# A change to a kernel

A Trainium2 kernel in raw Bass. Each change is traced through the code before it is run; then its result is given, and at the end why.

## The inputs

From the reference program:

~~~python
D_MODEL = 2048
BATCH = 1
SEQ = 256
DEPTH = 1
DEC_BATCH = 8
DEC_SEQ = 1
PAST_LEN = 2048
PAGE_SIZE = 128
A_GROUPS = 8
A_GROUP_DIM = D_MODEL // 16
A_WIDTH = A_GROUPS * A_GROUP_DIM
CHUNK = 128
B_HEADS = 8
B_HEAD_K = 128
B_HEAD_V = D_MODEL // 16
B_KW = B_HEADS * B_HEAD_K
B_VW = B_HEADS * B_HEAD_V
HGRN_CHUNK = 64
N_EXPERTS = 16
N_EXPERT_GROUPS = 4
EXPERTS_PER_GROUP = N_EXPERTS // N_EXPERT_GROUPS
TOP_K = 2
D_FF = D_MODEL // 2
ALPHA = (2.0 * DEPTH) ** 0.25
BETA = (8.0 * DEPTH) ** -0.25
LN_EPS = 1e-5
IN_COLS = 2 * A_WIDTH + 2 * B_KW + 2 * B_VW + 2 * D_MODEL
kernel_name = "hybrid_sgu_hgrn2_grouped_moe_deepnorm_step"
_drawn_inputs = setup_inputs
def setup_inputs(seed: int = 0) -> dict:
    key = jax.random.key(seed)
    ks = jax.random.split(key, 24)
    f32 = jnp.float32
    def nrm(k, shape, scale):
        return scale * jax.random.normal(k, shape, f32)
    return {
        "x_prompt": nrm(ks[0], (BATCH, SEQ, D_MODEL), 1.0),
        "x_sample": nrm(ks[1], (DEC_BATCH, DEC_SEQ, D_MODEL), 1.0),
        "state_hgrn": nrm(ks[2], (DEPTH, DEC_BATCH, B_HEADS, B_HEAD_K, B_HEAD_V), 0.5),
        "w_in": nrm(ks[3], (DEPTH, D_MODEL, IN_COLS), D_MODEL ** -0.5),
        "sgu_ln_g": 1.0 + nrm(ks[4], (DEPTH, A_WIDTH), 0.02),
        "sgu_ln_b": nrm(ks[5], (DEPTH, A_WIDTH), 0.02),
        "w_s": nrm(ks[6], (DEPTH, A_GROUPS, CHUNK, CHUNK), CHUNK ** -0.5),
        "b_s": 1.0 + nrm(ks[7], (DEPTH, A_GROUPS, CHUNK), 0.1),
        "lb_logits": nrm(ks[8], (DEPTH, B_KW), 0.5),
        "hgrn_norm_g": 1.0 + nrm(ks[9], (DEPTH, B_VW), 0.02),
        "w_out_a": nrm(ks[10], (DEPTH, A_WIDTH, D_MODEL), BETA * A_WIDTH ** -0.5),
        "w_out_b": nrm(ks[11], (DEPTH, B_VW, D_MODEL), BETA * B_VW ** -0.5),
        "w_o": nrm(ks[12], (DEPTH, D_MODEL, D_MODEL), BETA * D_MODEL ** -0.5),
        "ln1_g": 1.0 + nrm(ks[13], (DEPTH, D_MODEL), 0.02),
        "ln1_b": nrm(ks[14], (DEPTH, D_MODEL), 0.02),
        "router_w": nrm(ks[15], (D_MODEL, N_EXPERTS), D_MODEL ** -0.5),
        "router_b": nrm(ks[16], (N_EXPERTS,), 0.01),
        "w_gate": nrm(ks[17], (DEPTH, N_EXPERTS, D_MODEL, D_FF), D_MODEL ** -0.5),
        "w_up": nrm(ks[18], (DEPTH, N_EXPERTS, D_MODEL, D_FF), D_MODEL ** -0.5),
        "w_down": nrm(ks[19], (DEPTH, N_EXPERTS, D_FF, D_MODEL), BETA * D_FF ** -0.5),
        "ln2_g": 1.0 + nrm(ks[20], (DEPTH, D_MODEL), 0.02),
        "ln2_b": nrm(ks[21], (DEPTH, D_MODEL), 0.02),
    }
def setup_inputs(seed=0):
    import zlib
    import numpy as np
    out = dict(_drawn_inputs(seed))
    spreads = {}
    factors = {'sgu_ln_g': 22.142,
     'sgu_ln_b': 21.312,
     'hgrn_norm_g': 23.339,
     'ln2_g': 23.55,
     'ln2_b': 22.71,
     'router_b': 2.805,
     'b_s': 4.107}
    for name, (base, spread) in spreads.items():
        noise = np.random.default_rng([zlib.crc32(name.encode()), seed]).standard_normal(out[name].shape)
        drawn = base * np.exp(spread * noise) if base else spread * noise
        out[name] = __import__('jax').numpy.asarray(drawn.astype(out[name].dtype))
    for name, factor in factors.items():
        out[name] = (out[name] * factor).astype(out[name].dtype)
    return out
~~~

## The kernel

This version passes the check below. Parts that the changes do not touch are left out, as marked.

~~~python
from contextlib import ExitStack
import numpy as np
import concourse.bass as bass
from concourse import mybir
F32 = mybir.dt.float32
F32R = mybir.dt.float32r
I32 = mybir.dt.int32
ALU = mybir.AluOpType
ACT = mybir.ActivationFunctionType
AX = mybir.AxisListType
P = 128
D = 2048
NP_ = 256
NS = 8
T = NP_ + NS
KD = D // P
H = 8
W = H * P
FF = D // 2
E = 16
EG = 4
# ... lines 22 to 25 left out
NPAIR = E // 2
# ... lines 27 to 29 left out
SLOT = 4096
# ... lines 31 to 37 left out
QW = KD * P
UNITS = 24
# ... lines 40 to 45 stand in the diff
WARM_UP = 15
CUTS = (0, 2, 4, 6, 8, 10, 13, 16)
CHUNKS = len(CUTS) - 1
KEEP_WARM = 20
FIRST = 3
BLK = 32
# ... lines 52 to 62 left out
def build(nc, x_t, w_in, ws_t, w00, b_s, lng, lnb, lbl, normg, state, woa, wob, wo, ln1g, ln1b, rw, rb,
          wg, wu, wd, ln2g, ln2b, y, st_p, st_s, v_s):
    with ExitStack() as ctx:
        def sem(name):
            return ctx.enter_context(nc.semaphore(name))
        HT = H * T
# ... lines 69 to 82 left out
        reg_pk, pk_b = place("reg_pk", [P, 2 * HT])
        reg_qg, qg_b = place("reg_qg", [P, 2 * HT])
        def ring_slot(s):
            return low[:, s, :] if s < 4 else high[:, s - 4, :]
        def by_block(slot):
            return slot.rearrange("p (k n) -> p k n", k=8)
        def slot_of(m):
            return m % 8
# ... lines 91 to 159 left out
        def by_row(rows, tt, c):
            return x1[rows, tt, 1024 * (c // 2):1024 * (c // 2) + 1024].rearrange("t (w p) -> t w p", w=8)[:, :, 64 * (c % 2):64 * (c % 2) + 64]
        def natural(tt, rows, c):
# ... lines 163 to 168 stand in the diff
        ln2_rows = reg_pk[:, KD * P:KD * P + 512]
        pick_swap = reg_pk[:, KD * P + 512:KD * P + 512 + 2 * P + 32]
        ln2q = low[:, 3, 0:1024].rearrange("p (a c) -> p a c", c=512)
        acc = reg_qg[:, 0:2 * D].rearrange("p (a c) -> p a c", c=D)
        xtf = xt[:, :, :].rearrange("p k t -> p (k t)")
        hid = xtf[:, 0:512]
# ... lines 175 to 177 left out
        hidt = xtf[:, 512:1024].rearrange("p (j f s) -> p j f s", j=4, f=2)
        ob = xtf[:, 1024:1024 + D]
        once = {7: xtf[:, 0:SLOT], 9: reg_qg[:, 0:SLOT]}
        shift_rows = xtf[:, 0:2 * P]
        acc_s = xtf[:, 1024 + D:1536 + D]
        pick_t = xtf[:, 1536 + D:1536 + D + 2 * P + 32]
# ... lines 184 to 190 stand in the diff
            a = at[0]
# ... lines 192 to 198 left out
        stat = take(90).rearrange("p (a n s) -> p a n s", a=3, s=6)
        mv = take(3 * 4).rearrange("p (a s) -> p a s", s=4)
        nm = take(3)
# ... lines 202 to 230 left out
        logit, ex, top2, sel, rank, chosen, mask2 = (t3() for _ in range(7))
# ... lines 232 to 237 left out
        more, number, which, wtmp = (rtake(4 * E).rearrange("p (e b) -> p e b", b=4) for _ in range(4))
# ... lines 239 to 254 left out
        psum = [ctx.enter_context(nc.psum_tensor(f"bank{b}", [P, 512], F32)) for b in range(8)]
        x_in = [sem(f"x_in{q}") for q in range(CHUNKS - 1)]; side_in = sem("side_in"); par_in = sem("par_in"); ws_ready = sem("ws_ready"); ln1_in = sem("ln1_in"); router_in = sem("router_in")
        landed = [sem(f"landed{s}") for s in range(8)]; both_landed = x_in[1:5]
        w_used = sem("w_used"); once_in = {7: sem("once_in7"), 9: sem("once_in9")}
# ... lines 259 to 274 left out
        o_sq = sem("o_sq"); n_mm = sem("n_mm"); n_std = sem("n_std")
        upper_free = sem("upper_free"); outs = sem("outs"); vs_out = sem("vs_out")
        h_tr = sem("h_tr"); h_ev = sem("h_ev"); l_var = sem("l_var"); l_std = sem("l_std"); l_shift = sem("l_shift"); x1_ready = sem("x1_ready"); res_mm = sem("res_mm"); res_ev = sem("res_ev")
        rw_ready = sem("rw_ready"); sums_mm = sem("sums_mm"); sums_ready = sem("sums_ready"); raw_mm = sem("raw_mm"); raw_ev = sem("raw_ev"); lg_mm = sem("lg_mm"); r_max = sem("r_max"); r_exp = sem("r_exp")
        sel_ready = sem("sel_ready"); rank_mm = sem("rank_mm"); count_mm = sem("count_mm"); plan_ready = sem("plan_ready")
        picked = sem("picked"); g_mm = sem("g_mm"); g_ev = sem("g_ev")
# ... lines 281 to 287 stand in the diff
        LEVEL_AT = [I0 + 4, V0 + 1, V0 + 5, V0 + 10, V0 + 15, V0 + 18, V0 + 21, V0 + 24]
# ... lines 289 to 299 left out
        def _(sp):
# ... lines 301 to 307 left out
            def weights(experts, m):
                at_col = SLOT * (UNIT_ORDER[m][2] % 2)
                return two_units(experts, m)[:, at_col:at_col + SLOT]
# ... lines 311 to 337 left out
            sp.wait_ge(raw_mm, 1)
            once_unit(7)
            once_unit(9)
            def expert_pair(i, experts, first=False, last=False):
                for m in range(ONCE, SINGLES) if first else ():
                    back = 10 if m < ONCE + 7 else 9 if m < ONCE + 8 else 8
# ... lines 344 to 353 stand in the diff
                    src = wd[experts[1], :, 512 * q:512 * q + 512].rearrange("(k p) n -> p k n", p=P)
                    if m < UNITS - 1:
                        sp.dma_start(by_block(ring_slot(s)), src).then_inc(landed[s], 16)
                    else:
                        sp.dma_start(by_block(ring_slot(s))[:, 0:4, :], src[:, 0:4, :]).then_inc(landed[s], 16)
                        sp.dma_start(by_block(ring_slot(s))[:, 4:8, :], src[:, 4:8, :]).then_inc(half_in, 16)
# ... lines 360 to 362 left out
            expert_pair(NPAIR - 1, (E - 2, E - 1), last=True)
            sp.wait_ge(plan_ready, 1)
# ... lines 365 to 371 stand in the diff
                    expert_pair(j + NPAIR, (e0, e1))
            sp.wait_ge(w_used, pairs * UNITS + ((NPAIR - 1) * UNITS + W_FREE + 20))
# ... lines 374 to 394 stand in the diff
            def link(ins):
                n[0] += 1
                ins.then_inc(pool_chain, 1)
                pool.wait_ge(pool_chain, n[0])
            link(pool.memset(ident[:, :], 0.0))
            link(pool.affine_select(out=ident[:, :], in_=ident[:, :], compare_op=ALU.not_equal, fill=1.0, base=0,
                                    pattern=[[-1, P]], channel_multiplier=1))
            pool.memset(eps, EPS)
            link(pool.memset(mask[:, :, :], 0.0))
            pool.affine_select(out=mask[:, 0, :], in_=mask[:, 0, :], compare_op=ALU.not_equal, fill=1.0, base=0,
                               pattern=[[-1, P]], channel_multiplier=1)
# ... lines 406 to 478 left out
            pool.wait_ge(gemm, N_IN + N_OUT + KD)
# ... lines 480 to 491 stand in the diff
                    pool.dma_start(ln2_rows[32 * c + a:32 * c + a + 1, :], par[512 * c:512 * c + 512].unsqueeze(0)).then_inc(rows_in, 16)
            pool.wait_ge(outs, 16)
            pool.wait_ge(vs_out, 16)
            for a in range(4):
                pool.wait_ge(s_out[a], 16 * 2)
        @block.tensor
        def _(pe):
# ... lines 499 to 732 left out
            def fill(times, bank=psum[1]):
                for _ in range(times):
                    pe.matmul(bank[:, 0:P], ones[:, :], ones[:, :], start=True, stop=True)
# ... lines 736 to 762 left out
            def gather(p, parts):
                pe.wait_ge(picked, p + 1)
# ... lines 765 to 771 stand in the diff
                if first and m < SINGLES:
                    s = first_slot(m) if m < ONCE else refill_slot(m)
# ... lines 774 to 790 stand in the diff
                        mm = pe.matmul(psum[2 * a + part][64 * half:64 * half + 64, :], xg[:, k, CAP * a:CAP * a + CAP],
                                       wt[:, kk, 512 * half:512 * half + 512], start=(k == 0), stop=(k == KD - 1))
                mm.then_inc(w_used, 1)
# ... lines 794 to 808 left out
            def expert(i, a, gathered=True, last=False, first=False, own=False):
                if gathered and a == 0:
                    pe.wait_ge(g_ev, i * 4 + 6)
                for part in range(2):
                    for q in range(2 if a == 1 and part == 0 else 0, 4):
                        if not gathered and part == 0:
                            if q == 0:
                                pe.wait_ge(x1_ready, 3)
                                gather_part(0, 0)
# ... lines 818 to 826 stand in the diff
                        if last and a == 0 and part == 0:
                            residual(q)
            def pick_transposed(i, first=False, last=False):
# ... lines 830 to 841 left out
            def scatter_first(i, done):
                if done == 1:
# ... lines 844 to 846 left out
                    for nn in range(4):
                        half, cols = nn % 2, slice(512 * (nn // 2), 512 * (nn // 2) + 512)
                        rows = slice(64 * half, 64 * half + 64)
                        mm = pe.matmul(psum[6 + half][32 * nn:32 * nn + 32, :], (pick_t, pick_swap)[half][rows, 2 * P:2 * P + 32], ob[rows, cols], start=True, stop=True)
                        if nn >= 2:
                            mm.then_inc(early_mm, 1)
                elif 2 <= done < 6:
                    tt, two = divmod(done - 2, 2)
                    pe.wait_ge(early_ev, 2 * (done - 2) + 1)
# ... lines 856 to 865 stand in the diff
                    pe.wait_ge(res_ev, 4)
                pe.wait_ge(hid_ev, i * 2 + (a + 1))
                pe.wait_ge(ob_act, i * 2 + (a + 1))
                pe.wait_ge(ob_dve, i * 2 + (a + 1))
                for q in range(4):
                    wt = unit(i, UNIT_ORDER.index((a, 2, q)), first, own).rearrange("p (k n) -> p k n", k=2)
                    for kk in range(2):
                        k = 2 * q + kk
                        for nn in range(4):
# ... lines 875 to 902 stand in the diff
                            pe.wait_ge(half_in, 32)
                        for half in range(2):
                            mm = pe.matmul(psum[4 + c % 2][64 * half:64 * half + 64, 0:256], hidt[:, k % 4, k // 4, :],
# ... lines 906 to 908 left out
                    mm.then_inc(w_used, 1)
                scatter_last(i, 3)
# ... lines 911 to 925 stand in the diff
                    pe.wait_ge(sc_ev, i * N_SC + 2 * c)
                for tt in range(2):
                    for half, chosen in enumerate((pick_swap, pick_t)):
                        rows = slice(64 * half, 64 * half + 64)
                        mm = pe.matmul(psum[6 + half][:, 256 * tt:256 * tt + 256], chosen[rows, P * tt:P * tt + P], ob[rows, 256 * c:256 * c + 256], start=True, stop=True)
                        if tt:
                            mm.then_inc(sc_mm, 1)
            def scatter(i):
                pe.wait_ge(ob_act, i * 2 + 3)
                pe.wait_ge(ob_dve, i * 2 + 3)
# ... lines 936 to 940 left out
                for b in range(1, N_SC):
                    tt, nn = divmod(b - 1, 4)
# ... lines 943 to 945 left out
            def pair(i, first=False, last=False, own=False):
# ... lines 947 to 959 left out
                else:
# ... lines 961 to 964 left out
                    if own:
                        scatter(i)
            pe.wait_ge(picked, 1)
# ... lines 968 to 1012 stand in the diff
            with pe.If(pairs < 1):
                last_norm(0)
            with pe.Else():
                gather(NPAIR, range(4))
                with pe.Fori(0, pairs) as j:
# ... lines 1018 to 1024 stand in the diff
            n = 0
# ... lines 1026 to 1147 left out
            def pair(i, last=False):
                for a in range(2):
                    act.wait_ge(w_used, i * UNITS + (W_FREE + (8, 20)[a]))
                    if last and a:
                        act.activation(hid, psum[2][:, :], ACT.Silu).then_inc(silu, 1)
# ... lines 1153 to 1176 stand in the diff
            with act.Fori(0, NPAIR - 1) as i:
                pair(i)
            pair(NPAIR - 1, last=True)
            act.wait_ge(plan_ready, 1)
            pairs = act.value_load(plan[0:1, 0:1], min_val=0, max_val=NOVP)
# ... lines 1182 to 1204 stand in the diff
        @block.vector
        def _(dve):
            chain = [0]
            def link(ins):
                chain[0] += 1
                ins.then_inc(dve_chain, 1)
                dve.wait_ge(dve_chain, chain[0])
# ... lines 1212 to 1559 left out
            def plan_end():
                link(dve.tensor_reduce(planf[:, 0:1], nmore, AX.X, ALU.add))
                link(dve.tensor_scalar(evens, ecol[:, 0:NOVP], 2.0, None, ALU.mult))
                link(dve.tensor_tensor(evens, planf[:, 0:1].broadcast_to([P, NOVP]), evens, ALU.is_gt))
                link(dve.tensor_reduce(planf[:, 0:1], evens, AX.X, ALU.add))
                dve.tensor_copy(plan, planf).then_inc(plan_ready, 1)
# ... lines 1566 to 1574 stand in the diff
            def add_first(i):
                dve.wait_ge(early_mm, 2)
                for nn in range(4):
                    rows = slice(32 * nn, 32 * nn + 32)
                    ins = dve.tensor_tensor(acc_s[rows, :], acc_s[rows, :], psum[6 + nn % 2][rows, :], ALU.add)
                ins.then_inc(early_ev, 1)
                for tt in range(2):
                    for nn in range(4):
                        part = acc[:, tt, 512 * nn:512 * nn + 512]
                        dve.wait_ge(early_mm, 2 + 4 * tt + nn + 1)
                        dve.tensor_tensor(part, part, psum[6 + nn % 2][:, :], ALU.add).then_inc(early_ev, 1)
            def add_part(i, c):
                for half in range(2):
                    at_col = 512 * c + 256 * half
                    part = acc[:, :, at_col:at_col + 256]
                    dve.wait_ge(sc_mm, i * N_SC + (2 * c + half + 1))
                    dve.tensor_tensor(part, part, psum[6 + half][:, :].rearrange("p (a n) -> p a n", n=256), ALU.add).then_inc(sc_ev, 1)
# ... lines 1592 to 1600 stand in the diff
                    dve.tensor_tensor(hid, hid, psum[3][:, :], ALU.mult).then_inc(hid_ready, 1)
                    return
                dve.tensor_tensor(hid_out, hid_out, by_hidden(psum[2 * a + 1][:, :]), ALU.mult).then_inc(hid_ready, 1)
            def result(i, a):
                dve.wait_ge(w_used, i * UNITS + (W_FREE + (14, 24)[a]))
# ... lines 1606 to 1634 left out
            def pair(i, last=False, own=False):
# ... lines 1636 to 1648 left out
                    result(i, 0)
                hidden(i, 1, last)
# ... lines 1651 to 1680 stand in the diff
                    if own:
# ... lines 1682 to 1699 left out
            pair(NPAIR - 1, last=True)
# ... lines 1701 to 1751 stand in the diff
                    pair(j + NPAIR, own=True)
                for tt in range(2):
                    for c in range(4):
                        dve.wait_ge(sc_ev, pairs * N_SC + NPAIR * N_SC)
                        ins = dve.bn_stats(stat[:, tt, c, :], acc[:, tt, 512 * c:512 * c + 512])
                ins.then_inc(again, 1)
                dve.wait_ge(again, 1)
# ... lines 1759 to 1767 stand in the diff
    import numpy as np
# ... lines 1769 to 1798 left out
~~~

## The check

Each version is built for the chip and then run in the instruction-level simulator with its race detector on. The run must end, and the outputs must be finite and agree with the reference within bounds. A version can fail by a data race, a semaphore race, a deadlock, NaN or inf, wrong values, a read of memory that it has not written, or a refusal by the build. The simulator fills memory that was never written with NaN and refuses most reads of bytes that still belong to an earlier tile.

## Change 1, to the kernel above

~~~diff
--- before.py
+++ after.py
@@ -40,6 +40,8 @@
 W_FREE = 0
 ONCE = 10
 SINGLES = ONCE + 10
+LAST_SINGLE = 14
+ALONE = (18, 19)
 UNIT_ORDER = [(0, p, q) for p in (0, 1) for q in range(4)] + [(1, 0, 0), (1, 0, 1)] + [(0, 2, q) for q in range(4)] + [(1, p, q) for p in range(3) for q in range(4) if (p, q) not in ((0, 0), (0, 1))]
 LEVELS = 8
 N_SC = 9
@@ -163,6 +165,7 @@
             return by_row(rows, tt, c).rearrange("t w p -> t p w")
         def by_eight(bank):
             return bank.rearrange("t (p w) -> t w p", w=8)
+        twins = reg_pk[:, KD * P + 1536:KD * P + 2048].rearrange("p (n r x) -> p n r x", n=4, r=4)
         xg = reg_pk[:, 0:KD * P].rearrange("p (k s) -> p k s", s=P)
         ln2_gain = low[:, 1, 0:D]
         scaled_acc = low[:, 2, :].rearrange("p (a c) -> p a c", c=D)
@@ -184,7 +187,6 @@
         ident, _ = place("ident", [P, P])
         ones, _ = place("ones", [P, P])
         before = reg_qg[:, 2 * D:2 * D + P]
-        quarter = before
         small, _ = place("small", [P, 648])
         at = [0]
         def take(n):
@@ -281,7 +283,7 @@
         silu = sem("silu"); hid_ready = sem("hid_ready"); hid_tr = sem("hid_tr"); hid_ev = sem("hid_ev")
         ob_act = sem("ob_act"); ob_dve = sem("ob_dve"); weighted = sem("weighted"); pick_tr = sem("pick_tr"); pick_ev = sem("pick_ev")
         sc_mm = sem("sc_mm"); sc_ev = sem("sc_ev")
-        early_mm = sem("early_mm"); early_ev = sem("early_ev"); half_in = x_in[0]; rows_in = sem("rows_in"); gain_mm = sem("gain_mm"); gain_ev = sem("gain_ev"); xg_ready = sem("xg_ready"); shift_ready = sem("shift_ready"); shift_mm = sem("shift_mm"); shift_ev = sem("shift_ev"); rank_two = sem("rank_two"); ya_ready = sem("ya_ready"); ln2q_in = sem("ln2q_in"); quarter_ready = sem("quarter_ready"); s_part = sem("s_part"); s_avg = sem("s_avg"); lob_act = sem("lob_act"); lob_dve = sem("lob_dve"); again = sem("again"); y_ready = sem("y_ready"); ys_ready = sem("ys_ready"); y_out = sem("y_out")
+        early_mm = sem("early_mm"); early_ev = sem("early_ev"); half_in = x_in[0]; rows_in = sem("rows_in"); gain_mm = sem("gain_mm"); gain_ev = sem("gain_ev"); xg_ready = sem("xg_ready"); shift_ready = sem("shift_ready"); shift_mm = sem("shift_mm"); shift_ev = sem("shift_ev"); rank_two = sem("rank_two"); ya_ready = sem("ya_ready"); ln2q_in = sem("ln2q_in"); twin_ready = sem("twin_ready"); s_part = sem("s_part"); s_avg = sem("s_avg"); lob_act = sem("lob_act"); again = sem("again"); y_ready = sem("y_ready"); ys_ready = sem("ys_ready"); y_out = sem("y_out")
         zeroed = sem("zeroed"); dve_chain = sem("dve_chain")
         I0, V0, U0, GA0, GB0 = (start_of(s) for s in ("i", "v", "u", "ga", "gb"))
         DIAG_AT, I_TR_AT, V_TR_AT = I0 + 1, (I0 + 5, V0), (V0 + 4, V0 + 8)
@@ -344,10 +346,18 @@
                     s = refill_slot(m)
                     sp.wait_ge(w_used, W_FREE + m - back + 1)
                     sp.dma_start(ring_slot(s), weights(experts, m)).then_inc(landed[s], 16)
-                for m in range(SINGLES if first else 0, UNITS - 4 if last else UNITS, 2):
+                for m in range(SINGLES if first else 0, LAST_SINGLE if last else UNITS, 2):
                     s = slot_of(m)
+                    if m in ALONE:
+                        for one in ALONE:
+                            sp.wait_ge(w_used, i * UNITS + (W_FREE + one - 7))
+                            sp.dma_start(ring_slot(slot_of(one)), weights(experts, one)).then_inc(landed[slot_of(one)], 16)
+                        continue
                     sp.wait_ge(w_used, i * UNITS + (W_FREE + m - 6))
                     sp.dma_start(two_slots(s), two_units(experts, m)).then_inc(both_landed[s // 2], 16)
+                for m in range(LAST_SINGLE, UNITS - 4) if last else ():
+                    sp.wait_ge(w_used, i * UNITS + (W_FREE + m - 7))
+                    sp.dma_start(ring_slot(slot_of(m)), weights(experts, m)).then_inc(landed[slot_of(m)], 16)
                 for m in range(UNITS - 4, UNITS) if last else ():
                     s, q = slot_of(m), m % 4
                     sp.wait_ge(w_used, i * UNITS + (W_FREE + m - 7))
@@ -365,7 +375,7 @@
             pairs = sp.value_load(plan[0:1, 0:1], min_val=0, max_val=NOVP)
             with sp.If(pairs > 0):
                 sp.wait_ge(gain_ev, 4)
-                sp.wait_ge(xg_ready, 7)
+                sp.wait_ge(xg_ready, 5)
                 with sp.Fori(0, pairs) as j:
                     e0 = sp.value_load(plan[0:1, bass.ds(j * 2 + 1, 1)], min_val=0, max_val=E - 1)
                     e1 = sp.value_load(plan[0:1, bass.ds(j * 2 + 2, 1)], min_val=0, max_val=E - 1)
@@ -374,21 +384,19 @@
             for a, par in enumerate((ln2g, ln2b)):
                 for nn in range(4):
                     sp.dma_start(ln2q[32 * nn:32 * nn + 32, a, :], par[512 * nn:512 * nn + 512].partition_broadcast(32)).then_inc(ln2q_in, 16)
-            def store(tt, c, made):
+            def store(tt, c, made, parts=1):
+                cols = slice(512 * c, 512 * c + 512 * parts)
                 sp.wait_ge(ya_ready if tt else y_ready, made)
-                sp.dma_start(y[P * tt:P * tt + P, 512 * c:512 * c + 512], acc[:, tt, 512 * c:512 * c + 512]).then_inc(y_out, 16)
+                sp.dma_start(y[P * tt:P * tt + P, cols], acc[:, tt, cols]).then_inc(y_out, 16)
             store(0, 0, 1)
-            store(1, 1, 1)
-            store(1, 2, 2)
+            store(1, 0, 2, 2)
             store(0, 1, 2)
-            store(1, 0, 3)
+            store(1, 2, 4, 2)
             store(0, 2, 3)
-            store(0, 3, 4)
-            store(1, 3, 4)
             sp.wait_ge(ys_ready, 1)
             for nn in range(2):
                 sp.dma_start(y[2 * P:2 * P + NS, 512 * nn:512 * nn + 512], acc_s[32 * nn:32 * nn + NS, :]).then_inc(y_out, 16)
-            sp.wait_ge(y_out, 16 * 12)
+            sp.wait_ge(y_out, 16 * 10)
         @block.gpsimd
         def _(pool):
             n = [0]
@@ -480,12 +488,6 @@
             link(pool.memset(before, 1.0))
             pool.affine_select(out=before, in_=before, compare_op=ALU.is_ge, fill=0.0, base=-1,
                                pattern=[[1, P]], channel_multiplier=-1).then_inc(consts, 1)
-            pool.wait_ge(rank_mm, 1)
-            link(pool.memset(quarter, 0.0))
-            for off in range(-3, 4):
-                link(pool.affine_select(out=quarter, in_=quarter, compare_op=ALU.not_equal, fill=0.25, base=32 * off,
-                                        pattern=[[-1, P]], channel_multiplier=1))
-            pool.nop().then_inc(quarter_ready, 1)
             pool.wait_ge(hid_ready, 2 * NPAIR - 1)
             for c in range(4):
                 for a, par in enumerate((ln2g, ln2b)):
@@ -765,7 +767,7 @@
                 pe.wait_ge(pick_ev, p)
                 for r in parts:
                     gather_part(p, r)
-            def unit(i, m, first=False, own=False):
+            def unit(i, m, first=False, own=False, last=False):
                 if first and m in once:
                     pe.wait_ge(once_in[m], 32)
                     return once[m]
@@ -774,17 +776,26 @@
                     pe.wait_ge(landed[s], 16 if m < ONCE else 32 if m < ONCE + 8 else 48)
                     return ring_slot(s)
                 s = slot_of(m)
-                made = (1 if s >= 4 and not own else 0) + m // 8 + 1
+                if m in ALONE and not first:
+                    pe.wait_ge(landed[s], i * 16 + 48)
+                    return ring_slot(s)
+                if last and m >= LAST_SINGLE:
+                    pe.wait_ge(landed[s], 48)
+                    return ring_slot(s)
+                made = (1 if s >= 4 else 0) + m // 8 + 1
+                if own:
+                    made -= (1, 0, 1, 2)[s // 2]
+                doubles = 2 if s // 2 == 1 else 3
                 if first:
                     pe.wait_ge(both_landed[s // 2], 16 * 2)
                 else:
-                    pe.wait_ge(both_landed[s // 2], i * 48 + (16 * (made + 1) - 48))
+                    pe.wait_ge(both_landed[s // 2], i * (16 * doubles) + 16 * (made + 1 - doubles))
                 return ring_slot(s)
             def column_unit(m):
-                pe.wait_ge(landed[slot_of(m)], 16 * 3)
+                pe.wait_ge(landed[slot_of(m)], 64 if m >= UNITS - 2 else 48)
                 return by_block(ring_slot(slot_of(m)))
-            def gate_or_up(i, a, part, q, first, own=False):
-                wt = unit(i, UNIT_ORDER.index((a, part, q)), first, own).rearrange("p (k n) -> p k n", k=4)
+            def gate_or_up(i, a, part, q, first, own=False, last=False):
+                wt = unit(i, UNIT_ORDER.index((a, part, q)), first, own, last).rearrange("p (k n) -> p k n", k=4)
                 for kk in range(4):
                     k = 4 * q + kk
                     for half in range(2):
@@ -818,9 +829,12 @@
                                 pe.wait_ge(x1_ready, 7)
                                 gather_part(0, 1)
                             pe.wait_ge(g_ev, 3 + q)
-                        gate_or_up(i, a, part, q, first, own)
+                        gate_or_up(i, a, part, q, first, own, last)
                         if last and a:
                             scatter_first(i, 4 * part + q - 1)
+                            if 4 * part + q == UNITS - 18:
+                                pe.wait_ge(rows_in, 16 * 8)
+                                gain_out((0, 1)).then_inc(gain_mm, 1)
                         if not gathered and part == 0 and q < 2:
                             pe.wait_ge(x1_ready, 12)
                             gather_part(0, q + 2)
@@ -856,10 +870,10 @@
                     for half in range(2):
                         rows = slice(64 * half, 64 * half + 64)
                         pe.matmul(psum[6 + half][:, :], (pick_t, pick_swap)[half][rows, P * tt:P * tt + P], ob[rows, 512 * two:512 * two + 512], start=True, stop=True).then_inc(early_mm, 1)
-            def hid_transposed(i, a):
+            def hid_transposed(i, a, bank=None):
                 pe.wait_ge(hid_ready, i * 2 + (a + 1))
                 for j in range(4):
-                    mm = pe.transpose(psum[2 * a][:, P * j:P * (j + 1)], hid[:, P * j:P * (j + 1)], ident[:, :])
+                    mm = pe.transpose(psum[2 * a if bank is None else bank][:, P * j:P * (j + 1)], hid[:, P * j:P * (j + 1)], ident[:, :])
                 mm.then_inc(hid_tr, 1)
             def down(i, a, gathered_next=True, first=False, own=False):
                 if a == 0 and not gathered_next:
@@ -875,28 +889,28 @@
                             mm = pe.matmul(psum[4 + nn // 2][64 * (nn % 2):64 * (nn % 2) + 64, :], hidt[:, k % 4, k // 4, :],
                                            wt[:, kk, 512 * nn:512 * nn + 512], start=(k == 0), stop=(k == 7))
                     mm.then_inc(w_used, 1)
-            def gain_out():
-                for c in range(4):
+            def gain_out(parts=range(4)):
+                for c in parts:
                     rows = slice(32 * c, 32 * c + 2)
                     mm = pe.matmul(psum[c if c < 2 else 4 + c][:, :], ident[rows, 32 * c:32 * c + 1].broadcast_to([2, P]), ln2_rows[rows, :], start=True, stop=True)
                 return mm
             def down_last(i):
-                pe.wait_ge(rows_in, 16 * 8)
                 pe.wait_ge(pick_ev, i + 1)
                 pe.wait_ge(early_ev, 9)
-                gain_out().then_inc(gain_mm, 1)
+                gain_out((2, 3)).then_inc(gain_mm, 1)
+                pe.wait_ge(gain_ev, 2)
+                for half in range(2):
+                    pe.matmul(psum[half][:, 0:256], ident[:, :], acc_s[:, 256 * half:256 * half + 256], start=True, stop=False)
                 pe.wait_ge(ob_act, i * 2 + 2)
                 pe.wait_ge(ob_dve, i * 2 + 2)
                 fill(1, psum[5])
-                hid_transposed(i, 1)
-                fill(2, psum[5])
+                hid_transposed(i, 1, 4)
+                for tt in range(2):
+                    pe.matmul(psum[2 + tt][:, :], ident[:, :], acc[:, tt, 1536:2048], start=True, stop=False)
                 pe.wait_ge(hid_ev, i * 2 + 2)
-                pe.wait_ge(ob_act, i * 2 + 2)
-                pe.wait_ge(ob_dve, i * 2 + 2)
                 for c in range(4):
                     if c >= 2:
                         pe.wait_ge(lob_act, c - 1)
-                        pe.wait_ge(lob_dve, c - 1)
                     wt = column_unit(20 + c)
                     for k in range(8):
                         if c == 3 and k == 4:
@@ -911,15 +925,19 @@
                 for nn in range(4):
                     for half, chosen in enumerate((pick_swap, pick_t)):
                         rows = slice(64 * half, 64 * half + 64)
-                        mm = pe.matmul(psum[4 + half][32 * nn:32 * nn + 32, 0:256], chosen[rows, 2 * P:2 * P + 32], ob[rows, 256 * nn:256 * nn + 256], start=True, stop=True)
+                        mm = pe.matmul(psum[half][32 * nn:32 * nn + 32, 0:256], chosen[rows, 2 * P:2 * P + 32], ob[rows, 256 * nn:256 * nn + 256], start=False, stop=True)
                 mm.then_inc(sc_mm, 1)
             def scatter_last(i, c):
                 if c < 3:
                     pe.wait_ge(lob_act, c + 1)
-                    pe.wait_ge(lob_dve, c + 1)
                 else:
                     pe.wait_ge(ob_act, i * 2 + 3)
-                    pe.wait_ge(ob_dve, i * 2 + 3)
+                    for n, (tt, half) in enumerate(((0, 0), (1, 1), (0, 1), (1, 0))):
+                        rows = slice(64 * half, 64 * half + 64)
+                        mm = pe.matmul(psum[2 + tt][:, 256 * half:256 * half + 256], (pick_swap, pick_t)[half][rows, P * tt:P * tt + P], ob[rows, 768:1024], start=False, stop=True)
+                        if n >= 2:
+                            mm.then_inc(sc_mm, 1)
+                    return
                 if c == 0:
                     pe.wait_ge(gain_ev, 4)
                 if c:
@@ -968,45 +986,50 @@
             pair(0, first=True)
             with pe.Fori(1, NPAIR - 1) as i:
                 pair(i)
-            def sample_average(n):
-                pe.wait_ge(s_part, n + 1)
-                pe.matmul(psum[0][:, n:n + 1], quarter, mv[:, 2, n:n + 1], start=True, stop=True).then_inc(s_avg, 1)
-            def norm_bank(tt, c):
-                return psum[(0, 1, 2, 4)[c] if tt == 0 else (3, 6, 7, 5)[c]]
-            def carried(c, ready):
-                pe.wait_ge(xg_ready, ready)
-                pe.matmul(norm_bank(1, c)[:, :], ident[:, :], scaled_acc[:, 1, 512 * c:512 * c + 512], start=True, stop=False)
-            def shifted(tt, c):
+            def sample_stats():
+                pe.wait_ge(twin_ready, 1)
+                pe.wait_ge(s_part, 1)
+                for nn in range(4):
+                    mm = pe.matmul(psum[5][:, 12 * nn:12 * nn + 12], twins[:, nn, :, :].rearrange("p r x -> p (r x)"),
+                                   stat[:, 2, 0:2, :].rearrange("p n s -> p (n s)"), start=True, stop=True)
+                mm.then_inc(s_avg, 1)
+            def carried(tt, c, bank):
+                pe.matmul(psum[bank][:, :], ident[:, :], scaled_acc[:, tt, 512 * c:512 * c + 512], start=True, stop=False)
+            def shifted(tt, c, bank):
                 rows = slice(32 * c, 32 * c + 2)
-                pe.matmul(norm_bank(tt, c)[:, :], shift_rows[rows, P * tt:P * tt + P], ln2_rows[rows, :], start=(tt == 0), stop=True).then_inc(rank_two, 1)
+                pe.matmul(psum[bank][:, :], shift_rows[rows, P * tt:P * tt + P], ln2_rows[rows, :], start=(tt == 0 and c < 3), stop=True).then_inc(rank_two, 1)
             def last_norm(made):
-                carried(0, made + 2)
-                pe.wait_ge(sc_ev, (NPAIR - 1) * N_SC + 8)
-                carried(1, made + 4)
-                carried(2, made + 5)
-                fill(5)
+                pe.wait_ge(sc_ev, (NPAIR - 1) * N_SC + 6)
+                pe.wait_ge(xg_ready, made + 2)
+                carried(1, 0, 6)
+                pe.wait_ge(xg_ready, made + 4)
+                carried(1, 1, 7)
+                fill(8, psum[5])
                 pe.wait_ge(shift_ready, 1)
                 for tt in range(2):
-                    coef = stat[:, 0, 4, 0:2] if tt == 0 else mv[:, 1, 0:3:2]
                     for c in range(4):
-                        mm = pe.matmul(psum[0][32 * c:32 * c + 2, P * tt:P * tt + P], coef, ident[:, :], start=True, stop=True)
+                        coef = stat[:, 0, 4, 0:2] if tt == 0 and c < 3 else mv[:, tt, 0:3:2]
+                        mm = pe.matmul(psum[4][32 * c:32 * c + 2, P * tt:P * tt + P], coef, ident[:, :], start=True, stop=True)
                 mm.then_inc(shift_mm, 1)
-                fill(2)
+                fill(1, psum[5])
+                sample_stats()
                 pe.wait_ge(shift_ev, 1)
-                shifted(0, 0)
-                shifted(1, 1)
-                shifted(1, 2)
-                pe.wait_ge(sc_ev, NPAIR * N_SC)
-                shifted(0, 3)
-                shifted(1, 0)
-                shifted(0, 1)
-                shifted(0, 2)
-                pe.wait_ge(quarter_ready, 1)
-                pe.wait_ge(y_ready, 1)
-                sample_average(0)
-                carried(3, made + 7)
-                sample_average(1)
-                shifted(1, 3)
+                shifted(0, 0, 4)
+                shifted(1, 0, 6)
+                pe.wait_ge(l_var, 4)
+                shifted(0, 1, 5)
+                shifted(1, 1, 7)
+                pe.wait_ge(xg_ready, made + 6)
+                carried(1, 2, 3)
+                shifted(1, 2, 3)
+                pe.wait_ge(xg_ready, made + 7)
+                shifted(0, 2, 2)
+                pe.wait_ge(ya_ready, 1)
+                carried(1, 3, 6)
+                shifted(1, 3, 6)
+                pe.wait_ge(ya_ready, 2)
+                carried(0, 3, 7)
+                shifted(0, 3, 7)
             pe.wait_ge(plan_ready, 1)
             pairs = pe.value_load(plan[0:1, 0:1], min_val=0, max_val=NOVP)
             pair(NPAIR - 1, last=True)
@@ -1018,7 +1041,7 @@
                     pair(j + NPAIR, own=True)
                 pe.wait_ge(sc_ev, pairs * N_SC + NPAIR * N_SC)
                 gain_out().then_inc(gain_mm, 1)
-                last_norm(7)
+                last_norm(5)
         @block.scalar
         def _(act):
             evac_of = {}
@@ -1153,24 +1176,27 @@
                     else:
                         act.activation(hid_out, by_hidden(psum[2 * a][:, :]), ACT.Silu).then_inc(silu, 1)
                     act.wait_ge(hid_tr, i * 2 + (a + 1))
-                    act.copy(hidt.rearrange("p j f s -> p (j f s)"), psum[2 * a][:, :]).then_inc(hid_ev, 1)
+                    act.copy(hidt.rearrange("p j f s -> p (j f s)"), psum[4 if last and a else 2 * a][:, :]).then_inc(hid_ev, 1)
                     if a == 0:
                         act.wait_ge(pick_tr, i + 1)
                         if last:
                             act.copy(pick_swap, psum[6][:, 0:2 * P + 32])
                         act.copy(pick_t, psum[7][:, 0:2 * P + 32]).then_inc(pick_ev, 1)
                     if last and a:
-                        act.wait_ge(gain_mm, 1)
-                        for c in range(4):
+                        act.wait_ge(gain_mm, 2)
+                        for c in range(2, 4):
                             act.copy(ln2_gain[:, 512 * c:512 * c + 512], psum[c if c < 2 else 4 + c][:, :]).then_inc(gain_ev, 1)
                         act.activation(spare[:, 2:3], eps, ACT.Sqrt)
                         for c in range(4):
                             act.wait_ge(w_used, i * UNITS + (W_FREE + 20 + c + 1))
-                            act.copy(ob[0:64, 256 * c:256 * c + 256], psum[4 + c % 2][0:64, 0:256]).then_inc(lob_act if c < 3 else ob_act, 1)
+                            act.copy(ob[:, 256 * c:256 * c + 256], psum[4 + c % 2][:, 0:256]).then_inc(lob_act if c < 3 else ob_act, 1)
                     else:
                         act.wait_ge(w_used, i * UNITS + (W_FREE + (14, 24)[a]))
                         if last:
                             act.copy(ob[:, 0:512], psum[4][:, :]).then_inc(ob_act, 1)
+                            act.wait_ge(gain_mm, 1)
+                            for c in range(2):
+                                act.copy(ln2_gain[:, 512 * c:512 * c + 512], psum[c][:, :]).then_inc(gain_ev, 1)
                         else:
                             act.copy(ob[64 * a:64 * a + 64, 0:512], psum[4][0:64, :])
                             act.copy(ob[64 * a:64 * a + 64, 512:1024], psum[4][64:128, :]).then_inc(ob_act, 1)
@@ -1182,23 +1208,26 @@
             with act.If(pairs > 0):
                 with act.Fori(0, pairs) as j:
                     pair(j + NPAIR)
-                act.wait_ge(gain_mm, 2)
+                act.wait_ge(gain_mm, 3)
                 for c in range(4):
                     act.copy(ln2_gain[:, 512 * c:512 * c + 512], psum[c if c < 2 else 4 + c][:, :]).then_inc(gain_ev, 1)
                 act.wait_ge(again, 3)
             act.wait_ge(l_var, 3)
             act.activation(mv[:, 0:2, 2], mv[:, 0:2, 1], ACT.Sqrt, bias=eps).then_inc(l_std, 1)
             act.wait_ge(shift_mm, 1)
-            act.copy(shift_rows[0:98, :], psum[0][0:98, 0:2 * P]).then_inc(shift_ev, 1)
-            def scaled(c, made):
+            act.copy(shift_rows[0:98, :], psum[4][0:98, 0:2 * P]).then_inc(shift_ev, 1)
+            def scaled(tt, c, bank, made):
                 act.wait_ge(rank_two, made)
-                act.activation(acc[:, 1, 512 * c:512 * c + 512], psum[(3, 6, 7, 5)[c]][:, :], ACT.Identity, scale=mv[:, 1, 3:4]).then_inc(ya_ready, 1)
-            scaled(1, 2)
-            scaled(2, 3)
-            scaled(0, 5)
+                act.activation(acc[:, tt, 512 * c:512 * c + 512], psum[bank][:, :], ACT.Identity, scale=mv[:, tt, 3:4]).then_inc(ya_ready, 1)
+            scaled(1, 0, 6, 2)
+            scaled(1, 1, 7, 4)
             act.wait_ge(l_var, 4)
             act.activation(mv[:, 2, 2:3], mv[:, 2, 1:2], ACT.Sqrt, bias=eps).then_inc(l_std, 1)
-            scaled(3, 8)
+            scaled(1, 2, 3, 5)
+            scaled(1, 3, 6, 7)
+            scaled(0, 3, 7, 8)
+            act.wait_ge(ya_ready, 5)
+            act.dma_start(y[0:P, 1536:2048], acc[:, 0, 1536:2048]).then_inc(y_out, 16)
             act.wait_ge(ys_ready, 1)
             for nn in range(2, 4):
                 act.dma_start(y[2 * P:2 * P + NS, 512 * nn:512 * nn + 512], acc_s[32 * nn:32 * nn + NS, :]).then_inc(y_out, 16)
@@ -1566,9 +1595,6 @@
             def weigh(p):
                 dve.tensor_tensor(pick[:, :, :, :], pick[:, :, :, :], wt_at[:, :, bass.ds(p * 2, 2)].unsqueeze(3).broadcast_to([P, 3, 2, CAP]),
                                   ALU.mult).then_inc(weighted, 1)
-            def out_part(i, c):
-                dve.wait_ge(w_used, i * UNITS + (W_FREE + 20 + c + 1))
-                dve.tensor_copy(ob[64:128, 256 * c:256 * c + 256], psum[4 + c % 2][64:128, 0:256]).then_inc(lob_dve if c < 3 else ob_dve, 1)
             def result_first(i):
                 dve.wait_ge(w_used, i * UNITS + (W_FREE + 14))
                 dve.tensor_copy(ob[:, 512:1024], psum[5][:, :]).then_inc(ob_dve, 1)
@@ -1592,9 +1618,9 @@
             def stats_part(i, tt, c):
                 dve.wait_ge(sc_ev, i * N_SC + (2 * c + 2))
                 return dve.bn_stats(stat[:, tt, c, :], acc[:, tt, 512 * c:512 * c + 512])
-            def gain_part(tt, c):
+            def gain_part(tt, c, own=False):
                 cols = slice(512 * c, 512 * c + 512)
-                dve.tensor_tensor(scaled_acc[:, tt, cols], acc[:, tt, cols], ln2_gain[:, cols], ALU.mult).then_inc(xg_ready, 1)
+                dve.tensor_tensor(scaled_acc[:, tt, cols], psum[2 + tt][:, :] if own else acc[:, tt, cols], ln2_gain[:, cols], ALU.mult).then_inc(xg_ready, 1)
             def hidden(i, a, last=False):
                 dve.wait_ge(silu, i * 2 + (a + 1))
                 if last:
@@ -1651,30 +1677,24 @@
                 if last:
                     dve.wait_ge(early_ev, N_SC)
                     dve.memset(stat[:, 0, 4, 1:2], 1.0)
-                    out_part(i, 0)
-                    for c in range(4):
+                    for c in range(3):
                         add_part(i, c)
-                        ins = stats_part(i, 0, c)
-                        if c < 3:
+                        stats_part(i, 0, c)
+                        stats_part(i, 1, c)
+                        if c == 0:
                             dve.wait_ge(gain_ev, 4)
                         if c < 2:
-                            out_part(i, c + 1)
-                            stats_part(i, 1, c)
                             gain_part(0, c)
-                            gain_part(1, c)
-                        elif c == 2:
-                            dve.wait_ge(sc_ev, i * N_SC + 2 * c + 2)
-                            gain_part(1, c)
-                            out_part(i, c + 1)
-                            stats_part(i, 1, c)
-                            gain_part(0, c)
-                        else:
-                            link(stats_part(i, 1, c))
+                        gain_part(1, c)
+                    for tt in range(2):
+                        dve.wait_ge(sc_mm, i * N_SC + (7 + tt))
+                        ins = dve.bn_stats(stat[:, tt, 3, :], psum[2 + tt][:, :])
+                    dve.sem_inc(ob_dve, 1)
+                    link(ins)
                     for tt in range(2):
                         dve.bn_aggr(mv[:, tt, 0:2], stat[:, tt, 0:4, :].rearrange("p n s -> p (n s)")).then_inc(l_var, 1)
                     dve.wait_ge(l_var, 3)
-                    dve.tensor_scalar(mv[:, 1, 0:1], mv[:, 1, 0:1], -1.0, None, ALU.mult)
-                    gain_part(1, 3)
+                    dve.tensor_scalar(mv[:, 0:2, 0], mv[:, 0:2, 0], -1.0, None, ALU.mult)
                 else:
                     take_gathered(i + 1)
                     result(i, 1)
@@ -1701,51 +1721,52 @@
             dve.wait_ge(plan_ready, 1)
             pairs = dve.value_load(plan[0:1, 0:1], min_val=0, max_val=NOVP)
             ms = mv[:, 2, :]
-            def sample_add():
-                dve.wait_ge(sc_mm, NPAIR * N_SC)
-                dve.tensor_tensor(acc_s[:, 0:256], acc_s[:, 0:256], psum[4][:, 0:256], ALU.add)
-                dve.tensor_tensor(acc_s[:, 256:512], acc_s[:, 256:512], psum[5][:, 0:256], ALU.add).then_inc(sc_ev, 1)
             def scaled(c, made):
                 cols = slice(512 * c, 512 * c + 512)
                 dve.wait_ge(rank_two, made)
-                dve.scalar_tensor_tensor(out=acc[:, 0, cols], in0=scaled_acc[:, 0, cols], scalar=mv[:, 0, 3:4], in1=psum[(0, 1, 2, 4)[c]][:, :],
+                dve.scalar_tensor_tensor(out=acc[:, 0, cols], in0=scaled_acc[:, 0, cols], scalar=mv[:, 0, 3:4], in1=psum[(4, 5, 2)[c]][:, :],
                                          op0=ALU.mult, op1=ALU.add).then_inc(y_ready, 1)
+            def sample_half(half, own):
+                return psum[half][:, 0:256] if own else acc_s[:, 256 * half:256 * half + 256]
             def last_norm(own):
+                made = 0 if own else 5
                 dve.wait_ge(l_std, 2)
                 link(dve.reciprocal(mv[:, 0:2, 3], mv[:, 0:2, 2]))
-                dve.scalar_tensor_tensor(out=stat[:, 0, 4, 0:1], in0=mv[:, 0, 0:1], scalar=-1.0, in1=mv[:, 0, 3:4], op0=ALU.mult, op1=ALU.mult).then_inc(shift_ready, 1)
+                dve.tensor_tensor(stat[:, 0, 4, 0:1], mv[:, 0, 0:1], mv[:, 0, 3:4], ALU.mult).then_inc(shift_ready, 1)
                 if own:
-                    sample_add()
-                    dve.wait_ge(sc_ev, NPAIR * N_SC)
+                    dve.wait_ge(sc_mm, NPAIR * N_SC)
                 else:
                     dve.wait_ge(sc_ev, pairs * N_SC + NPAIR * N_SC)
-                link(dve.bn_stats(stat[:, 2, 0, :], acc_s))
-                dve.bn_aggr(ms[:, 0:2], stat[:, 2, 0, :]).then_inc(s_part, 1)
-                gain_part(0, 3)
-                dve.wait_ge(xg_ready, 8 if own else 15)
+                for half in range(2):
+                    ins = dve.bn_stats(stat[:, 2, half, :], sample_half(half, own))
+                ins.then_inc(s_part, 1)
+                gain_part(1, 3, own)
+                dve.wait_ge(s_avg, 1)
+                dve.bn_aggr(ms[:, 0:2], psum[5][:, 0:48]).then_inc(l_var, 1)
                 scaled(0, 1)
-                scaled(1, 6)
-                dve.wait_ge(s_part, 1)
-                dve.wait_ge(s_avg, 1)
-                link(dve.tensor_tensor(ms[:, 2:3], ms[:, 0:1], psum[0][:, 0:1], ALU.subtract))
-                link(dve.tensor_tensor(ms[:, 2:3], ms[:, 2:3], ms[:, 2:3], ALU.mult))
-                dve.tensor_tensor(ms[:, 1:2], ms[:, 1:2], ms[:, 2:3], ALU.add).then_inc(s_part, 1)
-                scaled(2, 7)
-                scaled(3, 4)
-                dve.wait_ge(s_avg, 2)
-                dve.tensor_copy(ms[:, 0:1], psum[0][:, 0:1])
-                dve.tensor_copy(ms[:, 1:2], psum[0][:, 1:2]).then_inc(l_var, 1)
+                gain_part(0, 3, own)
+                scaled(1, 3)
+                gain_part(0, 2)
                 dve.wait_ge(l_std, 3)
                 link(dve.reciprocal(ms[:, 3:4], ms[:, 2:3]))
                 dve.wait_ge(ln2q_in, 16 * 8)
-                link(dve.scalar_tensor_tensor(out=acc_s, in0=acc_s, scalar=ms[:, 0:1], in1=ln2q[:, 0, :], op0=ALU.subtract, op1=ALU.mult))
+                for half in range(2):
+                    cols = slice(256 * half, 256 * half + 256)
+                    ins = dve.scalar_tensor_tensor(out=acc_s[:, cols], in0=sample_half(half, own), scalar=ms[:, 0:1], in1=ln2q[:, 0, cols], op0=ALU.subtract, op1=ALU.mult)
+                link(ins)
                 dve.scalar_tensor_tensor(out=acc_s, in0=acc_s, scalar=ms[:, 3:4], in1=ln2q[:, 1, :], op0=ALU.mult, op1=ALU.add).then_inc(ys_ready, 1)
+                dve.wait_ge(xg_ready, made + 8)
+                scaled(2, 6)
             so_far = chain[0]
             with dve.If(pairs < 1):
                 last_norm(True)
             with dve.Else():
                 chain[0] = so_far
-                sample_add()
+                dve.wait_ge(sc_mm, NPAIR * N_SC)
+                for tt in range(2):
+                    dve.tensor_copy(acc[:, tt, 1536:2048], psum[2 + tt][:, :]).then_inc(sc_ev, 1)
+                dve.tensor_copy(acc_s[:, 0:256], psum[0][:, 0:256])
+                dve.tensor_copy(acc_s[:, 256:512], psum[1][:, 0:256]).then_inc(sc_ev, 1)
                 choose(NPAIR)
                 take_gathered(NPAIR)
                 with dve.Fori(0, pairs) as j:
@@ -1759,9 +1780,9 @@
                 for tt in range(2):
                     dve.bn_aggr(mv[:, tt, 0:2], stat[:, tt, 0:4, :].rearrange("p n s -> p (n s)")).then_inc(again, 1)
                 dve.wait_ge(again, 3)
-                dve.tensor_scalar(mv[:, 1, 0:1], mv[:, 1, 0:1], -1.0, None, ALU.mult)
+                dve.tensor_scalar(mv[:, 0:2, 0], mv[:, 0:2, 0], -1.0, None, ALU.mult)
                 dve.wait_ge(gain_ev, 8)
-                for tt, c in ((0, 0), (1, 0), (0, 1), (1, 1), (1, 2), (0, 2), (1, 3)):
+                for tt, c in ((0, 0), (1, 0), (0, 1), (1, 1), (1, 2)):
                     gain_part(tt, c)
                 last_norm(False)
 def kernel(**inputs):
~~~

### Trace

1. The diff in order:
   - Constants `LAST_SINGLE = 14` and `ALONE = (18, 19)` are added.
   - `twins` is a new view of `reg_pk`, columns KD*P+1536 to KD*P+2048. `quarter` is deleted.
   - Semaphores `quarter_ready` and `lob_dve` go, and `twin_ready` comes.
   - SP: units 18 and 19 load singly, units 14 to 19 of the last pair load singly, the `xg_ready` wait becomes 5, and the stores are merged.
   - Pool: the block that built `quarter` is removed.
   - PE `unit`/`column_unit`: new counts on `landed` and `both_landed`.
   - PE tail: gain matmuls for banks 0 and 1 move earlier. `acc_s` and acc columns 1536:2048 are carried into banks 0 to 3 by identity matmuls. `hid` transposes into bank 4. `sample_stats` replaces `sample_average`.
   - ACT: copies all 128 rows of `ob`, makes two gain copies earlier, and scales five tiles.
   - DVE: `out_part` and `sample_add` are gone, statistics are read from PSUM, and `bn_aggr` reads bank 5.

2. Paired-load counts. `both_landed = x_in[1:5]` starts at 16, as the old and new formulas both assume. For slots 2/3, a middle trip loads m=2 and m=10, so `doubles`=2. At i=1, m=2 the wait is 32+16*(1+1-2)=32, which is base 16 plus one load. For slot 4 at i=1, m=4: base 16, first pair m=20 gives 32, this load gives 48, and the wait is 48+16*(2+1-3)=48. These agree.

3. Own pairs, i=8. Pair 0 of slots stands at 16+6*48+32=336 after the last pair, and the next load gives 352; the wait is 384+16*(0+1-3)=352. Slots 2/3: 16+192+32=240, next 256; wait 256. Slots 4/5: 352, next 368; wait 384-16=368. Slots 6/7: 16+16+288+16=336, next 352; wait 384-32=352. All four close.

4. Single loads. Middle trips add 16 each, so i=1 waits 64, and i=7 waits 7*16+48=160 against 48+96+16=160. In the last pair, m=14 to 17 take slots 6, 7, 0, 1 from 32 to 48, as waited. Columns 20 and 21 (slots 4, 5) reach 48, and columns 22 and 23 reach 64, matching `64 if m >= UNITS - 2 else 48`.

5. Is a slot refilled before its reader ends? m=18 waits for i*24+11, so unit 10 (slot 2) is used; m=19 waits for 12. The paired load m=20 waits for 14. `w_used` is incremented by the matmul itself, and the Trainium skill's TensorE page gives matmul completion in program order, so these waits cover the reads.

6. Does the earlier gain copy into `ln2_gain = low[:, 1, 0:D]` overwrite unit 17, which sits in slot 1? The gain matmul is issued at `4 * part + q == UNITS - 18`, i.e. 6, part 1, q 2, after `gate_or_up` for UNIT_ORDER index 18. Unit 17 has been read by then, and ACT waits `gain_mm` 1. `scaled_acc` (slot 2) is written only after `add_part`, which follows unit 20. Ordered.

7. Do banks 0 and 1 collide? The gain matmuls follow a=0's `hid_ready` and `hid_ev`, waited in `hid_transposed` and `down`. PE then waits `gain_ev` 2 before carrying `acc_s` there. ACT makes those two copies in its a=0 branch, needing only `gain_mm` 1, which PE issues without needing ACT's a=1 work. No cycle.

8. Banks 2 and 3: the `acc` carry comes after `hid_ready` i*2+2, when SiLU has read bank 2 and the multiply has read bank 3. Transposing into bank 4 follows `ob_act` i*2+2, which ended the copy of bank 4. `early_ev` 9 makes columns 1536:2048 of `acc` final. The carries cover 256 or 512 columns on all 128 rows with `start=True`, so the written bits are set and later `start=False` matmuls add.

9. In `scatter_last` c=3, the third matmul is (0,1) and the fourth (1,0). Each completes its bank before its `sc_mm` increment, matching DVE's 7+tt wait.

10. `ob` rows: ACT now writes 0:128 for every c, and PE waits `lob_act` before banks 4/5 are reused. Removing `lob_dve` removes no reader of those banks, since `out_part` is gone too.

11. Next comes the new name `twins`. PE reads it in `sample_stats`, after `pe.wait_ge(twin_ready, 1)`. Who increments `twin_ready`? The name is created by this diff in `twin_ready = sem("twin_ready")`. Every added line was searched: Pool only loses lines (`pool.nop().then_inc(quarter_ready, 1)` and its builders), and ACT, DVE and SP add no `.then_inc(twin_ready, ...)`. Lines left out are untouched by the change, so they cannot use a name that did not exist before. `twin_ready` stays 0.

12. Is the wait reached? `last_norm(0)` runs when `pairs < 1`, and `last_norm(5)` runs otherwise. Both call `sample_stats()` unconditionally after `fill(1, psum[5])`. PE stops there for ever on either branch.

13. Who depends on PE then? `pe.wait_ge(shift_ev, 1)` and every `shifted` come later, so `rank_two` stays 0. ACT sticks at `scaled(1, 0, 6, 2)`. DVE passes `s_part` and sticks at `dve.wait_ge(s_avg, 1)`. SP sticks in `store(0, 0, 1)` on `y_ready`. No engine can raise `twin_ready`.

14. The missing writer would also leave `twins` without its pattern, but the read stands behind the wait and is never issued. Bank 5 at that moment holds only `fill` output, after DVE/ACT users have finished via `ob_act` i*2+3.

15. Weighing: the load counts, slot reuse and bank handovers examined before the tail all close. The certain fault on every schedule is the wait on `twin_ready`, which has no increment. A race ahead of it was not found, though some neighbouring lines are left out. The forecast is a hang: PE waits for ever on `twin_ready`, with ACT, DVE and SP behind it.

Verdict before the run: it deadlocks (chance of passing: 2 in 100).

### Result

The version failed with a data race.

~~~text
PsumBankConflict: PSUM bank conflict (core 0): PE WRITE(bank2) and the earlier PE WRITE(bank2) both use PSUM bank 2, partitions 0-31, and nothing orders them: the earlier instruction is PE instruction #8334 and engine PE is only synchronized with PE instructions through #8333. PSUM collision: two Tensor Engine matmuls from different row tiles (stationary operands at SBUF partitions 0 and 64, tiling mode 64x128) write the same PSUM bank quadrant (partitions 0-127 and 0-127) without ordering. The PE array runs different row tiles of one tiling mode concurrently; on trn2 this is NRT error 1004 (PSUM_COLLISION) at 4 or more fp32 columns per matmul and silently wrong sums at 1-2 columns.
Prior Instruction I-8452 :  PE Matmult wait:S[ob_act]>=17 out=[dt.float32@bank2_set:[[512, 128], [1, 256]]] in=[dt.float32@xt_52_set+1792:[[4224, 64], [1, 256]], dt.float32@reg_pk_54_set+2560:[[4224, 64], [1, 128]]] start_tensor_calc=False stop_tensor_calc=True tile_size=(64, 128) tile_position=(0, 0) 
Current Instruction I-8454 :  PE Matmult out=[dt.float32@bank2_set+256:[[512, 128], [1, 256]]] in=[dt.float32@xt_52_set+272128:[[4224, 64], [1, 256]], dt.float32@xt_52_set+273920:[[4224, 64], [1, 128]]] start_tensor_calc=False stop_tensor_calc=True tile_size=(64, 128) tile_position=(64, 0)  update:S[sc_mm]++1
~~~

## Trying a fix

The message names two unordered matmuls on bank 2: I-8452 from row tile 0, columns 0:256, and I-8454 from row tile 64, columns 256:512. They are n=0 and n=2 of the new loop in `scatter_last`; n=1 and n=3 repeat the slip on bank 3. Step 9 counted completions only. Queue order does not separate row tiles, and the old `psum[6 + half]` gave each its own bank. A repair needs a PE wait on n=0 and n=1 before n=2; moving banks would break the carried sums. Behind it stands the fault of steps 11 to 13: `twins` has no writer. Four 12-column products need `twins[p, n, r, x]` equal to `ident[p, 32 * n + x]`. Pool can copy that after its output waits, likely when the region is free.

~~~diff
--- before.py
+++ after.py
@@ -283,5 +283,5 @@
         silu = sem("silu"); hid_ready = sem("hid_ready"); hid_tr = sem("hid_tr"); hid_ev = sem("hid_ev")
         ob_act = sem("ob_act"); ob_dve = sem("ob_dve"); weighted = sem("weighted"); pick_tr = sem("pick_tr"); pick_ev = sem("pick_ev")
-        sc_mm = sem("sc_mm"); sc_ev = sem("sc_ev")
+        sc_mm = sem("sc_mm"); sc_ev = sem("sc_ev"); tile_done = sem("tile_done")
         early_mm = sem("early_mm"); early_ev = sem("early_ev"); half_in = x_in[0]; rows_in = sem("rows_in"); gain_mm = sem("gain_mm"); gain_ev = sem("gain_ev"); xg_ready = sem("xg_ready"); shift_ready = sem("shift_ready"); shift_mm = sem("shift_mm"); shift_ev = sem("shift_ev"); rank_two = sem("rank_two"); ya_ready = sem("ya_ready"); ln2q_in = sem("ln2q_in"); twin_ready = sem("twin_ready"); s_part = sem("s_part"); s_avg = sem("s_avg"); lob_act = sem("lob_act"); again = sem("again"); y_ready = sem("y_ready"); ys_ready = sem("ys_ready"); y_out = sem("y_out")
         zeroed = sem("zeroed"); dve_chain = sem("dve_chain")
@@ -497,4 +497,5 @@
             for a in range(4):
                 pool.wait_ge(s_out[a], 16 * 2)
+            pool.tensor_copy(twins, ident[:, :].rearrange("p (n x) -> p n x", n=4).unsqueeze(2).broadcast_to([P, 4, 4, 32])).then_inc(twin_ready, 1)
         @block.tensor
         def _(pe):
@@ -935,7 +936,8 @@
                     for n, (tt, half) in enumerate(((0, 0), (1, 1), (0, 1), (1, 0))):
                         rows = slice(64 * half, 64 * half + 64)
+                        if n == 2:
+                            pe.wait_ge(tile_done, 2)
                         mm = pe.matmul(psum[2 + tt][:, 256 * half:256 * half + 256], (pick_swap, pick_t)[half][rows, P * tt:P * tt + P], ob[rows, 768:1024], start=False, stop=True)
-                        if n >= 2:
-                            mm.then_inc(sc_mm, 1)
+                        mm.then_inc(sc_mm if n >= 2 else tile_done, 1)
                     return
                 if c == 0:
~~~

The wait at n=2 counts both earlier matmuls, so each bank's second row tile starts after its first has completed; `sc_mm` keeps its counts. The Pool copy fills `twins` before its only reader and supplies the missing increment, while the semaphore total returns to that of the passing version. The risks are a hidden use of `reg_pk` columns 3584 to 4096 and a later fault in the tail, which has never run; passing is more likely than not. Chance of passing: 72 in 100.

The patched version stopped with an error in the simulator.

~~~text
RuntimeError: I-8456: start=False matmul into bank2 outside an open accumulation group in that PSUM bank (none started, already stopped, or the data belongs to another group): missing start=True?
~~~

### A second try, on top of the first

The run shows the row-tile conflict gone and another fault that it hid. I-8456 is, counting the added wait and the added Pool copy, the matmul n=2 on bank 2. The carry opens one group there with `start=True, stop=False`; n=0 then has `stop=True` and closes it, so n=2 with `start=False` finds none open. Bank 3 repeats this at n=1 and n=3. Only the closing matmul may stop: n=2 and n=3. In the sample sums, one carry of `acc_s` spans four quadrants of bank 0 or 1, and four `stop=True` matmuls each end one quadrant. The gate matmuls already run groups on separate partitions of one bank, stopping one before the other, so one carry per quadrant gives each stop its own start.

~~~diff
--- before.py
+++ after.py
@@ -902,5 +902,6 @@
                 pe.wait_ge(gain_ev, 2)
                 for half in range(2):
-                    pe.matmul(psum[half][:, 0:256], ident[:, :], acc_s[:, 256 * half:256 * half + 256], start=True, stop=False)
+                    for nn in range(4):
+                        pe.matmul(psum[half][32 * nn:32 * nn + 32, 0:256], ident[:, 32 * nn:32 * nn + 32], acc_s[:, 256 * half:256 * half + 256], start=True, stop=False)
                 pe.wait_ge(ob_act, i * 2 + 2)
                 pe.wait_ge(ob_dve, i * 2 + 2)
@@ -938,5 +939,5 @@
                         if n == 2:
                             pe.wait_ge(tile_done, 2)
-                        mm = pe.matmul(psum[2 + tt][:, 256 * half:256 * half + 256], (pick_swap, pick_t)[half][rows, P * tt:P * tt + P], ob[rows, 768:1024], start=False, stop=True)
+                        mm = pe.matmul(psum[2 + tt][:, 256 * half:256 * half + 256], (pick_swap, pick_t)[half][rows, P * tt:P * tt + P], ob[rows, 768:1024], start=False, stop=(n >= 2))
                         mm.then_inc(sc_mm if n >= 2 else tile_done, 1)
                     return
~~~

Banks 2 and 3 now have one start and one stop each, the stop coming on the matmul that raises `sc_mm`. In banks 0 and 1 each quadrant is opened by its own identity columns, which give the same rows of `acc_s`, and closed by its own scatter. The remaining risk is the tail after these matmuls: the `twins` region, the statistics from bank 5 and the `xg_ready` and `rank_two` counts, which close when recounted. Chance of passing: 73 in 100.

The patched version passed the check.

The pass confirms the wait, the stops and the `twins` copy together; the split `acc_s` carry was not tested alone, and no chip run was made. The patch cures the fault. The rule asks only that n=0 end before n=2 and n=1 before n=3; the wait also holds n=2 for n=1, which writes bank 3. The first try's "A repair needs a PE wait" and "moving banks would break the carried sums" are too strong: one bank per row tile, with the carries and the readers of the sums moved to match, would also keep the rule. That `reg_pk` was free for `twins` was a guess at left-out lines.

## Why change 1 failed

The rule is in the first message and on the Trainium skill's PSUM page: different row tiles may not write one bank and quadrant at once, and disjoint columns do not help. Before the change, `psum[6 + half]` tied each bank to one row tile.

The second fault is one of grouping. Here the simulator lets a matmul with `start=False` write a bank only while a group is open there, and `stop=True` ends the group for the other columns too. The same page measured no effect of the stop flag (`last_mm`) on hardware, so this rule is the simulator's.

The row-tile fault is not. A chip is exposed to it: 256 columns per matmul lies in the range (4 or more) where error 1004 was measured. This kernel on a chip: not run.

The trace in hindsight. Step 9 went wrong. It walked exactly these matmuls and asked only whether "Each completes its bank before its `sc_mm` increment". It never set `rows` beside `psum[2 + tt]`. Step 5's use of in-order completion is sound for a semaphore, but it does not stop row tiles from overlapping. The clue was visible: c<3 still writes `psum[6 + half]`, one row tile per bank, while the new loop mixes both.

Step 8 let the later `start=False` matmuls add because the written bits are set. It did not follow the `stop=True` on the first of them, which the simulator refused once the collision was gone.

Steps 11 to 13 rightly found that `twin_ready` has no increment. No run reached that hang: `scatter_last` comes before `last_norm`, and the first try already supplied the writer. Step 15 ranked it first because the earlier collision was missed. Its statement that the bank handovers all close is false for banks 2 and 3, and its forecast of a hang as the outcome was wrong. Step 14's "holds only `fill` output" is also inexact, without effect here: `fill` writes columns 0:128 of bank 5, and columns 128:256 keep older products.

To carry over. When a change moves matmuls with fewer than 128 contraction rows to other PSUM banks, list each one's stationary start partition beside its bank and quadrants, and its start and stop flags. Two different row tiles of one tiling mode in one bank and quadrant need a wait or an explicit drain between them, even at disjoint columns, and for the simulator only the last matmul of a group in each quadrant should stop it.
